# Decoder layer with causal attention, spatial gating and memory attention branches

A Trainium2 kernel in Tile, and a series of changes to it. Each change is traced through the code, then its result is given.

The kernel streams 176 weight chunks of `[P, 2, 1024]` through three `raw` slots and splits each half into a rounded `hi` part and a remainder `lo`, four slots each, so that products run as `F32R` matmuls with correction terms. `feed(i)` emits loads up to chunk i+3 and splits up to chunk i+1, and `next_chunk` hands the chunks out strictly in the order of the list `chunks`. `tokens_out` and `channels_out` accumulate in five `acc` PSUM banks, while attention and mixing steps use three `aux` banks. Those steps are queued in `pending`, and each `tick()` between projections emits one step of every queued item; the last step of an item writes rows of `yhl[b]`, which `gated_branch(b)` then multiplies by the branch weights, gates and sums into `macc`. The framework derives semaphores from the order of reads and writes in the code, and a tile's slot is freed once all its accessors are done.

## The inputs

The reference program's inputs, by name, type and shape:

~~~text
x: float32 [1, 256, 2048]
mem: float32 [1, 256, 2048]
w_in: float32 [2048, 15360]
w_mem_k: float32 [2048, 1024]
w_mem_v: float32 [2048, 1024]
w_s: float32 [8, 128, 128]
b_s: float32 [8, 128]
ln_v_g: float32 [1024]
ln_v_b: float32 [1024]
w_branch_attn: float32 [1024, 2048]
w_branch_sgu: float32 [1024, 2048]
w_branch_mem: float32 [1024, 2048]
w_out: float32 [2048, 2048]
ln_g: float32 [2048]
ln_b: float32 [2048]
~~~

## The kernel

This version passes the check below.

~~~python
from contextlib import ExitStack
import concourse.bass as bass
import concourse.tile as tile
from concourse import mybir
from concourse.masks import make_identity
from concourse._compat import with_exitstack
F32 = mybir.dt.float32
F32R = mybir.dt.float32r
AF = mybir.ActivationFunctionType
ALU = mybir.AluOpType
AX = mybir.AxisListType
P = 128
D = 2048
S = 256
W = 1024
KT = D // P
NH = 8
MH = 4
ALPHA = 2.0 ** 0.25
EPS = 1e-5
MASKED = -3.0e38
@with_exitstack
def decoder_layer(ctx, tc, xT, memT, x_tok, w_vg, w_va, w_mv, w_ug, w_zg, w_za, w_qk, w_mk, w_zc,
                  w_qc, w_gate, w_br, w_o, w_sT, b_s, lnv_g, lnv_b, ln_g, ln_b, out):
    nc = tc.nc
    const = ctx.enter_context(tc.tile_pool(name="const", bufs=1))
    big = ctx.enter_context(tc.tile_pool(name="big", bufs=1))
    wts = ctx.enter_context(tc.tile_pool(name="wts", bufs=1))
    act = ctx.enter_context(tc.tile_pool(name="act", bufs=1))
    work = ctx.enter_context(tc.tile_pool(name="work", bufs=2))
    acc = ctx.enter_context(tc.tile_pool(name="acc", bufs=5, space=bass.MemoryType.PSUM))
    aux = ctx.enter_context(tc.tile_pool(name="aux", bufs=3, space=bass.MemoryType.PSUM))
    def split(hi, lo, v):
        nc.scalar.activation(hi, v, AF.Copy)
        nc.vector.tensor_tensor(lo, v, hi.bitcast(F32), op=ALU.subtract)
    AHEAD_LOAD, AHEAD_SPLIT = 3, 1
    chunks = []
    raw, parts = {}, {}
    ptr = {"load": 0, "split": 0}
    def load_chunk(i):
        t = wts.tile([P, 2, 1024], F32, tag="raw", name=f"raw{i}", bufs=3)
        raw[i] = t
        nc.sync.dma_start(t, chunks[i])
    def split_chunk(i):
        parts[i] = []
        for h in range(2):
            hi = wts.tile([P, 1024], F32R, tag="hi", name=f"hi{i}_{h}", bufs=4)
            lo = wts.tile([P, 1024], F32R, tag="lo", name=f"lo{i}_{h}", bufs=4)
            split(hi, lo, raw[i][:, h])
            parts[i].append((hi, lo))
        del raw[i]
    def feed(i):
        while ptr["load"] < min(len(chunks), i + AHEAD_LOAD + 1):
            load_chunk(ptr["load"])
            ptr["load"] += 1
        while ptr["split"] < min(len(chunks), i + AHEAD_SPLIT + 1):
            split_chunk(ptr["split"])
            ptr["split"] += 1
        return parts.pop(i)
    used = [0]
    def next_chunk():
        i = used[0]
        used[0] += 1
        return feed(i)
    for kp in range(8):
        chunks.append(w_vg[kp])
    for w in (w_ug, w_zg):
        for j in range(8):
            chunks.append(w[j])
    def gates_before(m):
        return range(3) if m == 0 else range(2 * m + 1, min(2 * m + 3, 16))
    def gate_chunks(b):
        for m in range(8):
            for n in gates_before(m):
                chunks.append(w_gate[b * 16 + n])
            chunks.append(w_br[b * 8 + m])
    gate_chunks(1)
    for kp in range(8):
        chunks.append(w_va[kp])
    for j in range(8):
        chunks.append(w_za[j])
    for j in range(16):
        chunks.append(w_qk[j])
    gate_chunks(0)
    for kp in range(8):
        chunks.append(w_mv[kp])
    for w in (w_mk, w_zc, w_qc):
        for j in range(8):
            chunks.append(w[j])
    gate_chunks(2)
    for j in range(16):
        chunks.append(w_o[j])
    chunks = [c.rearrange("p (h f) -> p h f", h=2) for c in chunks]
    pending = []
    def tick():
        for item in list(pending):
            item.pop(0)()
            if not item:
                pending.remove(item)
    def flush():
        while pending:
            tick()
    def new_acc(name):
        return acc.tile([P, 512], F32, tag="acc", name=name)
    def tokens_out(xhl, load_x, name):
        ps = [[new_acc(f"{name}{t}{n}") for n in range(2)] for t in range(2)]
        for kp in range(8):
            if load_x is not None:
                load_x(kp)
            halves = next_chunk()
            for kk in range(2):
                k = 2 * kp + kk
                hi, lo = halves[kk]
                for t in range(2):
                    xh = xhl[:, k, t * P:(t + 1) * P]
                    xl = xhl[:, k, S + t * P:S + (t + 1) * P]
                    for n in range(2):
                        nc.tensor.matmul(ps[t][n], xh, hi[:, n * 512:(n + 1) * 512], start=(k == 0), stop=False)
                    for n in range(2):
                        nc.tensor.matmul(ps[t][n], xh, lo[:, n * 512:(n + 1) * 512], start=False, stop=False)
                    for n in range(2):
                        nc.tensor.matmul(ps[t][n], xl, hi[:, n * 512:(n + 1) * 512], start=False,
                                         stop=(k == KT - 1))
        return ps
    def channels_mm(ps, xhl, k, hi, lo, first, last):
        nc.tensor.matmul(ps, hi, xhl[:, k, :], start=first, stop=False)
        nc.tensor.matmul(ps[:, S:2 * S], lo, xhl[:, k, 0:S], start=False, stop=last)
    def channels_out(xhl, name):
        halves = next_chunk()
        ps = new_acc(name)
        for k in range(KT):
            hi, lo = halves[k // 8]
            c = (k % 8) * P
            channels_mm(ps, xhl, k, hi[:, c:c + P], lo[:, c:c + P], k == 0, k == KT - 1)
        return ps
    def joined(out_ap, ps):
        lo = work.tile([P, S], F32, tag="evlo", name="evlo", bufs=2)
        nc.scalar.activation(lo, ps[:, S:2 * S], AF.Copy)
        nc.vector.tensor_tensor(out_ap, ps[:, 0:S], lo, op=ALU.add)
    def load_split_act(srcT, hl):
        def go(kp):
            t = wts.tile([P, 2, S], F32, tag="xraw", name=f"xraw{kp}", bufs=3)
            nc.scalar.dma_start(t, srcT[:, 2 * kp:2 * kp + 2, :])
            split(hl[:, 2 * kp:2 * kp + 2, 0:S], hl[:, 2 * kp:2 * kp + 2, S:2 * S], t)
        return go
    def rstd_of(mv, n, name):
        v = work.tile([P, n], F32, tag="rs_v", name=f"{name}v")
        r = work.tile([P, n], F32, tag="rs_r", name=f"{name}r")
        t = work.tile([P, n], F32, tag="rs_t", name=f"{name}t")
        nc.vector.tensor_scalar(v, mv[:, :, 1], EPS, None, op0=ALU.add)
        nc.scalar.activation(r, v, AF.Sqrt)
        nc.vector.reciprocal(r, r)
        nc.vector.tensor_tensor(t, r, r, op=ALU.mult)
        nc.vector.tensor_tensor(t, t, v, op=ALU.mult)
        nc.vector.tensor_scalar(t, t, -0.5, 1.5, op0=ALU.mult, op1=ALU.add)
        nc.vector.tensor_tensor(r, r, t, op=ALU.mult)
        return r
    xhl = big.tile([P, KT, 2 * S], F32R, tag="hl", name="xhl", bufs=2)
    vps = tokens_out(xhl, load_split_act(xT, xhl), "vg")
    ident = const.tile([P, P], F32, name="ident")
    make_identity(nc, ident)
    mask = const.tile([P, 384], F32, name="mask")
    nc.gpsimd.memset(mask, 0.0)
    for c0 in (0, 256):
        nc.gpsimd.affine_select(out=mask[:, c0:c0 + P], in_=mask[:, c0:c0 + P], compare_op=ALU.is_ge,
                                fill=MASKED, base=0, pattern=[[-1, P]], channel_multiplier=1)
    lnv = big.tile([P, 2, W], F32, tag="macc", name="lnv")
    nc.gpsimd.dma_start(lnv[:, 0], lnv_g.partition_broadcast(P))
    nc.gpsimd.dma_start(lnv[:, 1], lnv_b.partition_broadcast(P))
    bsw = act.tile([P, 2, W], F32, tag="act8", name="bsw", bufs=3)
    nc.gpsimd.dma_start(bsw[:, 0], b_s.partition_broadcast(P))
    nc.gpsimd.dma_start(bsw[:, 1], w_sT)
    ws_m = bsw[:, 1].rearrange("p (g t) -> p g t", g=NH)
    nc.gpsimd.affine_select(out=ws_m, in_=ws_m, compare_op=ALU.is_ge,
                            fill=0.0, base=0, pattern=[[0, NH], [1, P]], channel_multiplier=-1)
    vg = act.tile([P, 2, W], F32, tag="act8", name="vg", bufs=3)
    vst = work.tile([P, 2, 2, 6], F32, tag="vst", name="vst")
    vmv = work.tile([P, 2, 2], F32, tag="vmv", name="vmv")
    for t in range(2):
        for n in range(2):
            nc.scalar.activation(vg[:, t, n * 512:(n + 1) * 512], vps[t][n], AF.Gelu_apprx_tanh)
            nc.vector.bn_stats(vst[:, t, n], vg[:, t, n * 512:(n + 1) * 512])
        nc.vector.bn_aggr(vmv[:, t], vst[:, t].rearrange("p a b -> p (a b)"))
    vr = rstd_of(vmv, 2, "vg")
    for t in range(2):
        nc.vector.tensor_scalar(vg[:, t], vg[:, t], vmv[:, t, 0:1], vr[:, t:t + 1], op0=ALU.subtract, op1=ALU.mult)
        nc.vector.tensor_tensor(vg[:, t], vg[:, t], lnv[:, 0], op=ALU.mult)
        nc.vector.tensor_tensor(vg[:, t], vg[:, t], lnv[:, 1], op=ALU.add)
    gu = act.tile([P, NH, S], F32, tag="act8", name="gu", bufs=3)
    for j in range(8):
        ps = channels_out(xhl, f"u{j}")
        joined(gu[:, j], ps)
        nc.scalar.activation(gu[:, j], gu[:, j], AF.Gelu_apprx_tanh)
        tick()
    yhl = {}
    def new_y(b):
        yhl[b] = big.tile([P, NH, 2 * S], F32R, tag="y", name=f"yhl{b}")
    def put_y(b, j, y):
        split(yhl[b][:, j, 0:S], yhl[b][:, j, S:2 * S], y)
    new_y(1)
    def sgu_mix(j, z):
        def go():
            ps = aux.tile([P, 2, P], F32, tag="aux", name=f"mix{j}")
            for c in range(2):
                nc.tensor.matmul(ps[:, c], vg[:, c, j * P:(j + 1) * P], ws_m[:, j], start=(c == 0), stop=(c == 1),
                                 skip_group_check=True)
            m = work.tile([P, 2, P], F32, tag="t256", name=f"m{j}", bufs=4)
            nc.vector.tensor_tensor(m, ps, bsw[:, 0, j * P:(j + 1) * P][:, None, :].to_broadcast([P, 2, P]),
                                    op=ALU.add)
            m2 = m.rearrange("p c t -> p (c t)")
            nc.vector.tensor_tensor(m2, m2, gu[:, j], op=ALU.mult)
            nc.vector.tensor_tensor(m2, m2, z, op=ALU.mult)
            put_y(1, j, m2)
        return go
    def silu_tile(xs, j, name, dst=None):
        ps = channels_out(xs, f"{name}{j}")
        z = work.tile([P, S], F32, tag="gate", name=f"{name}z{j}", bufs=4) if dst is None else dst
        joined(z, ps)
        nc.scalar.activation(z, z, AF.Silu)
        return z
    for j in range(8):
        z = silu_tile(xhl, j, "zg")
        tick()
        pending.append([sgu_mix(j, z)])
    macc = big.tile([P, KT, S], F32, tag="macc", name="macc")
    order = {1: 0, 0: 1, 2: 2}
    mhl = [None]
    def gated_branch(b):
        sg = {}
        for m in range(8):
            for n in gates_before(m):
                ps = channels_out(xhl, f"g{b}_{n}")
                g = work.tile([P, S], F32, tag="gate", name=f"sg{b}_{n}", bufs=4)
                joined(g, ps)
                nc.scalar.activation(g, g, AF.Sigmoid)
                sg[n] = g
                tick()
            halves = next_chunk()
            for i in range(2):
                n = 2 * m + i
                hi, lo = halves[i]
                ps = new_acc(f"b{b}_{n}")
                for k in range(8):
                    channels_mm(ps, yhl[b], k, hi[:, k * P:(k + 1) * P], lo[:, k * P:(k + 1) * P], k == 0, k == 7)
                br = work.tile([P, S], F32, tag="t256", name=f"br{b}_{n}", bufs=4)
                joined(br, ps)
                if order[b] == 0:
                    nc.vector.tensor_tensor(macc[:, n], br, sg[n], op=ALU.mult)
                else:
                    nc.vector.tensor_tensor(br, br, sg[n], op=ALU.mult)
                    nc.vector.tensor_tensor(macc[:, n], macc[:, n], br, op=ALU.add)
                if order[b] == 2:
                    split(mhl[0][:, n, 0:S], mhl[0][:, n, S:2 * S], macc[:, n])
    gated_branch(1)
    flush()
    vps = tokens_out(xhl, None, "va")
    va = act.tile([P, 2, W], F32, tag="act8", name="va", bufs=3)
    for t in range(2):
        for n in range(2):
            eng = nc.scalar if n else nc.vector
            dst = va[:, t, n * 512:(n + 1) * 512]
            if n:
                nc.scalar.activation(dst, vps[t][n], AF.Copy)
            else:
                nc.vector.tensor_copy(dst, vps[t][n])
    sza = act.tile([P, NH, S], F32, tag="act8", name="sza", bufs=3)
    for j in range(8):
        silu_tile(xhl, j, "za", sza[:, j])
        tick()
    new_y(0)
    SC = float(P) ** -0.5
    def moba_head(h, q, k):
        st = {}
        def scores():
            ps = aux.tile([P, 384], F32, tag="aux", name=f"s{h}")
            nc.tensor.matmul(ps[:, 0:P], q[:, 0:P], k[:, 0:P], start=True, stop=False, skip_group_check=True)
            nc.tensor.matmul(ps[:, P:384], q[:, P:S], k, start=False, stop=True, skip_group_check=True)
            p = work.tile([P, 384], F32, tag="prob", name=f"p{h}")
            nc.vector.scalar_tensor_tensor(p, ps, SC, mask, op0=ALU.mult, op1=ALU.add)
            mx = work.tile([P, 2], F32, tag="mx", name=f"mx{h}")
            sm = work.tile([P, 2], F32, tag="sm", name=f"sm{h}")
            for i, sl in enumerate((slice(0, P), slice(P, 384))):
                nc.vector.tensor_reduce(mx[:, i:i + 1], p[:, sl], axis=AX.X, op=ALU.max, negate=True)
            for i, sl in enumerate((slice(0, P), slice(P, 384))):
                nc.scalar.activation(p[:, sl], p[:, sl], AF.Exp, bias=mx[:, i:i + 1], scale=1.0,
                                     accum_out=sm[:, i:i + 1])
            nc.vector.reciprocal(sm, sm)
            for i, sl in enumerate((slice(0, P), slice(P, 384))):
                nc.vector.tensor_scalar(p[:, sl], p[:, sl], sm[:, i:i + 1], None, op0=ALU.mult)
            st["p"] = p
        def transposes():
            ps = aux.tile([P, 384], F32, tag="aux", name=f"pt{h}")
            for i in range(3):
                nc.tensor.transpose(ps[:, i * P:(i + 1) * P], st["p"][:, i * P:(i + 1) * P], ident)
            pt = work.tile([P, 384], F32, tag="probT", name=f"ptT{h}")
            nc.scalar.activation(pt, ps, AF.Copy)
            st["pt"] = pt
        def values():
            pt = st["pt"]
            ps = aux.tile([P, S], F32, tag="aux", name=f"o{h}")
            c = slice(h * P, (h + 1) * P)
            nc.tensor.matmul(ps, va[:, 0, c], pt[:, 0:S], start=True, stop=False)
            nc.tensor.matmul(ps[:, P:S], va[:, 1, c], pt[:, S:384], start=False, stop=True)
            y = work.tile([P, S], F32, tag="t256", name=f"ya{h}", bufs=4)
            nc.vector.tensor_tensor(y, ps, sza[:, h], op=ALU.mult)
            put_y(0, h, y)
        return [scores, transposes, values]
    for h in range(8):
        ps = channels_out(xhl, f"q{h}")
        q = work.tile([P, S], F32, tag="qk", name=f"qT{h}", bufs=4)
        joined(q, ps)
        tick()
        ps = channels_out(xhl, f"k{h}")
        k = work.tile([P, S], F32, tag="qk", name=f"kT{h}", bufs=4)
        joined(k, ps)
        tick()
        pending.append(moba_head(h, q, k))
    gated_branch(0)
    flush()
    memhl = big.tile([P, KT, 2 * S], F32R, tag="hl", name="memhl", bufs=2)
    vps = tokens_out(memhl, load_split_act(memT, memhl), "mv")
    mv = act.tile([P, 2, W], F32, tag="act8", name="mv", bufs=3)
    for t in range(2):
        nc.vector.tensor_copy(mv[:, t, 0:512], vps[t][0])
        nc.scalar.activation(mv[:, t, 512:1024], vps[t][1], AF.Copy)
    mk = act.tile([P, NH, S], F32, tag="act8", name="mk", bufs=3)
    for j in range(8):
        ps = channels_out(memhl, f"mk{j}")
        joined(mk[:, j], ps)
        tick()
    szc = act.tile([P, NH, S], F32, tag="act8", name="szc", bufs=3)
    for j in range(8):
        silu_tile(xhl, j, "zc", szc[:, j])
        tick()
    new_y(2)
    MSC = float(2 * P) ** -0.5
    def mem_head(h, q):
        st = {}
        def scores():
            ps = aux.tile([P, 2, S], F32, tag="aux", name=f"ms{h}")
            for t in range(2):
                for kk in range(2):
                    nc.tensor.matmul(ps[:, t], q[kk][:, t * P:(t + 1) * P], mk[:, 2 * h + kk],
                                     start=(t == 0 and kk == 0), stop=(t == 1 and kk == 1), skip_group_check=True)
            mx = work.tile([P, 2], F32, tag="mx", name=f"mmx{h}")
            sm = work.tile([P, 2], F32, tag="sm", name=f"msm{h}")
            nc.vector.tensor_reduce(mx, ps, axis=AX.X, op=ALU.max)
            nc.vector.tensor_scalar(mx, mx, -MSC, None, op0=ALU.mult)
            p = work.tile([P, 2, S], F32, tag="prob", name=f"mp{h}")
            for t in range(2):
                nc.scalar.activation(p[:, t], ps[:, t], AF.Exp, bias=mx[:, t:t + 1], scale=MSC,
                                     accum_out=sm[:, t:t + 1])
            nc.vector.reciprocal(sm, sm)
            for t in range(2):
                nc.vector.tensor_scalar(p[:, t], p[:, t], sm[:, t:t + 1], None, op0=ALU.mult)
            st["p"] = p
        def transposes():
            ps = aux.tile([P, 2, S], F32, tag="aux", name=f"mpt{h}")
            for mi in range(2):
                for t in range(2):
                    nc.tensor.transpose(ps[:, mi, t * P:(t + 1) * P], st["p"][:, t, mi * P:(mi + 1) * P], ident)
            pt = work.tile([P, 2, S], F32, tag="probT", name=f"mptT{h}")
            nc.scalar.activation(pt, ps, AF.Copy)
            st["pt"] = pt
        def values():
            pt = st["pt"]
            ps = aux.tile([P, 2, S], F32, tag="aux", name=f"mo{h}")
            for dt in range(2):
                c = slice((2 * h + dt) * P, (2 * h + dt + 1) * P)
                for mi in range(2):
                    nc.tensor.matmul(ps[:, dt], mv[:, mi, c], pt[:, mi], start=(dt == 0 and mi == 0),
                                     stop=(dt == 1 and mi == 1), skip_group_check=True)
            for dt in range(2):
                y = work.tile([P, S], F32, tag="t256", name=f"yc{h}_{dt}", bufs=4)
                nc.vector.tensor_tensor(y, ps[:, dt], szc[:, 2 * h + dt], op=ALU.mult)
                put_y(2, 2 * h + dt, y)
        return [scores, transposes, values]
    for h in range(MH):
        q = []
        for kk in range(2):
            ps = channels_out(xhl, f"qc{h}_{kk}")
            q.append(work.tile([P, S], F32, tag="qk", name=f"qc{h}_{kk}", bufs=4))
            joined(q[kk], ps)
            tick()
        pending.append(mem_head(h, q))
    mhl[0] = big.tile([P, KT, 2 * S], F32R, tag="hl", name="mhl", bufs=2)
    gated_branch(2)
    flush()
    xres = big.tile([P, 2, D], F32, tag="y", name="xres")
    nc.scalar.dma_start(xres, x_tok.rearrange("t p d -> p t d"))
    g_bc = act.tile([P, D], F32, tag="act8", name="g_bc", bufs=3)
    nc.scalar.dma_start(g_bc, ln_g.partition_broadcast(P))
    b_bc = act.tile([P, D], F32, tag="act8", name="b_bc", bufs=3)
    nc.scalar.dma_start(b_bc, ln_b.partition_broadcast(P))
    fst = work.tile([P, 2, 4, 6], F32, tag="fst", name="fst")
    for n in range(4):
        ps = [new_acc(f"o{n}_{t}") for t in range(2)]
        for kq in range(4):
            halves = next_chunk()
            for kk in range(4):
                k = 4 * kq + kk
                hi, lo = halves[kk // 2]
                c = slice((kk % 2) * 512, (kk % 2 + 1) * 512)
                for t in range(2):
                    mh = mhl[0][:, k, t * P:(t + 1) * P]
                    ml = mhl[0][:, k, S + t * P:S + (t + 1) * P]
                    nc.tensor.matmul(ps[t], mh, hi[:, c], start=(k == 0), stop=False)
                    nc.tensor.matmul(ps[t], mh, lo[:, c], start=False, stop=False)
                    nc.tensor.matmul(ps[t], ml, hi[:, c], start=False, stop=(k == KT - 1))
        for t in range(2):
            r = xres[:, t, n * 512:(n + 1) * 512]
            nc.vector.scalar_tensor_tensor(r, r, ALPHA, ps[t], op0=ALU.mult, op1=ALU.add)
            nc.vector.bn_stats(fst[:, t, n], r)
    for t in range(2):
        mv2 = work.tile([P, 1, 2], F32, tag="fmv", name=f"fmv{t}")
        nc.vector.bn_aggr(mv2[:, 0], fst[:, t].rearrange("p a b -> p (a b)"))
        rs = rstd_of(mv2, 1, f"f{t}")
        for n in range(4):
            c = slice(n * 512, (n + 1) * 512)
            r = xres[:, t, c]
            nc.vector.tensor_scalar(r, r, mv2[:, 0, 0:1], rs[:, 0:1], op0=ALU.subtract, op1=ALU.mult)
            nc.vector.tensor_tensor(r, r, g_bc[:, c], op=ALU.mult)
            nc.vector.tensor_tensor(r, r, b_bc[:, c], op=ALU.add)
            nc.sync.dma_start(out[t, :, c], r)
_ARGS = ['xT', 'memT', 'x_tok', 'w_vg', 'w_va', 'w_mv', 'w_ug', 'w_zg', 'w_za', 'w_qk', 'w_mk', 'w_zc',
         'w_qc', 'w_gate', 'w_br', 'w_o', 'w_sT', 'b_s', 'lnv_g', 'lnv_b', 'ln_g', 'ln_b']
def _layout(inputs):
    import numpy as np
    a = {n: np.asarray(v) for n, v in inputs.items()}
    def act_t(v):
        return v[0].T.reshape(KT, P, S).transpose(1, 0, 2)
    def stat(w):
        k, n = w.shape
        return w.reshape(k // P, P, n // P, P).transpose(2, 1, 0, 3).reshape(n // P, P, k)
    def mov(w):
        return w.reshape(8, 2, P, W).transpose(0, 2, 1, 3).reshape(8, P, 2 * W)
    w_in = a["w_in"]
    col = lambda i, n=W: w_in[:, i * W:i * W + n]
    q, k = stat(col(0)), stat(col(1))
    br = [a[n].reshape(8, P, 8, 2, P).transpose(2, 1, 3, 0, 4).reshape(8, P, 2 * W)
          for n in ("w_branch_attn", "w_branch_sgu", "w_branch_mem")]
    return {
        "xT": act_t(a["x"]),
        "memT": act_t(a["mem"]),
        "x_tok": a["x"].reshape(2, P, D),
        "w_vg": mov(col(5)),
        "w_va": mov(col(2)),
        "w_mv": mov(a["w_mem_v"]),
        "w_ug": stat(col(4)),
        "w_zg": stat(col(6)),
        "w_za": stat(col(3)),
        "w_qk": np.stack([q, k], 1).reshape(16, P, D),
        "w_mk": stat(a["w_mem_k"]),
        "w_zc": stat(col(8)),
        "w_qc": stat(col(7)),
        "w_gate": stat(w_in[:, 9 * W:]),
        "w_br": np.concatenate(br, 0),
        "w_o": a["w_out"].reshape(4, 4, P, 4, 512).transpose(3, 0, 2, 1, 4).reshape(16, P, D),
        "w_sT": a["w_s"].transpose(2, 0, 1).reshape(P, W),
        "b_s": a["b_s"].reshape(W),
        "lnv_g": a["ln_v_g"],
        "lnv_b": a["ln_v_b"],
        "ln_g": a["ln_g"],
        "ln_b": a["ln_b"],
    }
def kernel(**inputs):
    import numpy as _np
    import concourse.bacc as _bacc
    import concourse.tile as _tile
    from concourse import mybir as _mybir
    from concourse.bass_utils import run_bass_kernel_spmd as _run
    nc = _bacc.Bacc("TRN2", target_bir_lowering=False, num_devices=1)
    laid = _layout(inputs)
    arrays, args = {}, []
    for name in _ARGS:
        v = _np.ascontiguousarray(laid[name])
        arrays[f"in_{name}_dram"] = v
        args.append(nc.dram_tensor(f"in_{name}_dram", v.shape, _mybir.dt.from_np(v.dtype), kind="ExternalInput").ap())
    args.append(nc.dram_tensor("out_0_dram", (2, P, D), F32, kind="ExternalOutput").ap())
    with _tile.TileContext(nc) as tc:
        decoder_layer(tc, *args)
    r = _run(nc, [arrays], core_ids=[0])
    return _np.asarray(r.results[0]["out_0_dram"]).reshape(1, S, D)
~~~

## The check

Each version is built for the chip and then run in the instruction-level simulator with its race detector on. The run must end, and the outputs must be finite and agree with the reference within bounds. A version can fail by a data race (a PSUM bank conflict among them), a semaphore race, a deadlock, NaN or inf, wrong values, a read of memory that it has not written, or a refusal by the build. The simulator fills memory that was never written with NaN and refuses most reads of bytes that still belong to an earlier tile. Tile gives a tile its slot at its first write; tiles of one tag take their slots in the order in which the code first writes them, while other ready work may be reordered; a deadlock over slots is found when the kernel is built.

## Change 1, to the kernel above

~~~diff
--- before.py
+++ after.py
@@ -140,8 +140,13 @@
     def load_split_act(srcT, hl):
         def go(kp):
             t = wts.tile([P, 2, S], F32, tag="xraw", name=f"xraw{kp}", bufs=3)
-            nc.scalar.dma_start(t, srcT[:, 2 * kp:2 * kp + 2, :])
-            split(hl[:, 2 * kp:2 * kp + 2, 0:S], hl[:, 2 * kp:2 * kp + 2, S:2 * S], t)
+            if kp == 0:
+                for kk in range(2):
+                    nc.sync.dma_start(t[:, kk], srcT[:, kk, :])
+                    split(hl[:, kk, 0:S], hl[:, kk, S:2 * S], t[:, kk])
+            else:
+                nc.sync.dma_start(t, srcT[:, 2 * kp:2 * kp + 2, :])
+                split(hl[:, 2 * kp:2 * kp + 2, 0:S], hl[:, 2 * kp:2 * kp + 2, S:2 * S], t)
         return go
     def rstd_of(mv, n, name):
         v = work.tile([P, n], F32, tag="rs_v", name=f"{name}v")
@@ -477,7 +482,7 @@
         arrays[f"in_{name}_dram"] = v
         args.append(nc.dram_tensor(f"in_{name}_dram", v.shape, _mybir.dt.from_np(v.dtype), kind="ExternalInput").ap())
     args.append(nc.dram_tensor("out_0_dram", (2, P, D), F32, kind="ExternalOutput").ap())
-    with _tile.TileContext(nc) as tc:
+    with _tile.TileContext(nc, schedule_with_timeline_sim=True) as tc:
         decoder_layer(tc, *args)
     r = _run(nc, [arrays], core_ids=[0])
     return _np.asarray(r.results[0]["out_0_dram"]).reshape(1, S, D)
~~~

The activation loads in `load_split_act` move from the scalar queue to the sync queue, with the first pair loaded and split one row block at a time, and the `TileContext` is built with `schedule_with_timeline_sim=True`. Two things are to be checked: whether the `xraw` and `raw` loads sharing the sync queue can always obtain their slots, and whether every part of `hl` is split from bytes already loaded.

In `go(kp)` each `xraw` load is followed by its split before `next_chunk()` is called, so `xraw{kp}` needs the slot of `xraw{kp-3}`, whose reader stands three trips earlier. `feed(0)` emits loads 0 to 3; `raw3` needs the slot of `raw0`, freed by `split_chunk(0)`, which needs only chunk 0 and unused `hi` and `lo` slots. Later, `raw{i}` waits for the split of chunk i-3, that split for the `hi` and `lo` slots of chunk i-5, and the matmuls of chunk i-5 for activation pair i-5, whose load is emitted before `raw{i}`. In the memory call pair kp goes with chunk 104+kp, and the differences are the same. Every wait points to an earlier load, and the scheduling flag leaves these dependencies as they are.

For `kp == 0` the two trips load `t[:, kk]` and split that same row into `hl[:, kk, 0:S]` and `hl[:, kk, S:2 * S]`. The other seven trips take rows `2 * kp:2 * kp + 2`. All 16 rows are written, each split behind the load of exactly the bytes it reads.

Verdict: it passes the check.

Result: the version passed the check.

## Change 2, on top of change 1

~~~diff
--- before.py
+++ after.py
@@ -40,13 +40,18 @@
     def load_chunk(i):
         t = wts.tile([P, 2, 1024], F32, tag="raw", name=f"raw{i}", bufs=3)
         raw[i] = t
-        nc.sync.dma_start(t, chunks[i])
+        if i > 0:
+            nc.sync.dma_start(t, chunks[i])
     def split_chunk(i):
         parts[i] = []
         for h in range(2):
             hi = wts.tile([P, 1024], F32R, tag="hi", name=f"hi{i}_{h}", bufs=4)
             lo = wts.tile([P, 1024], F32R, tag="lo", name=f"lo{i}_{h}", bufs=4)
-            split(hi, lo, raw[i][:, h])
+            for c in range(0, 1024, 512 if i == 0 else 1024):
+                e = slice(c, c + (512 if i == 0 else 1024))
+                if i == 0:
+                    nc.sync.dma_start(raw[i][:, h, e], chunks[i][:, h, e])
+                split(hi[:, e], lo[:, e], raw[i][:, h, e])
             parts[i].append((hi, lo))
         del raw[i]
     def feed(i):
~~~

The load of chunk 0 moves out of `load_chunk` into `split_chunk`, where it is issued in 512-column pieces, each followed by its split. Two things are to be checked: whether the four pieces cover all of `raw0`, `hi` and `lo` before the matmuls read them, and whether the order of first writes among `raw0` to `raw3` lets each obtain one of the three `raw` slots.

For chunk 0, `c` takes 0 and 512 for each of the two halves, so four loads fill the 2 x 1024 columns of `raw0`. Each is followed by a `split` of the same slice `e`, and the matmuls come after `parts[0]` is complete. The coverage is whole.

`feed(0)` first runs `load_chunk` for 0 to 3. With `if i > 0:`, chunk 0 only gets a tile object there, while `raw1`, `raw2` and `raw3` receive their first writes and take all three `raw` slots. `raw0` is first written afterwards, in `split_chunk(0)`, as the fourth tile of the tag.

A slot comes free when `raw1` has been read by `split_chunk(1)`. That split first writes `hi1_0`, and tiles of tag `hi` are first written in code order: `hi0_0`, `hi0_1`, `hi1_0`. `hi0_0` is written from `raw0`. So `raw0` waits for `raw1` to be released, that release waits for `hi1_0`, `hi1_0` waits for `hi0_0`, and `hi0_0` waits for `raw0`. `raw2` and `raw3` are released by still later splits.

Verdict: it deadlocks.

Result: the version deadlocked.

~~~text
DeadlockException: Deadlock detected!
Tile raw0_88 (needed by I-97, InstDMACopy from kernel.py::53) is waiting for a slot of tag 'raw' of pool 'wts' (bufs=3); all of that tag's slots are held by raw1_89, raw2_91, raw3_93.
If the tiles on a line above must be live at the same time, raise bufs= for their tag or give some of them another tag.
  line 490, in kernel: with _tile.TileContext(nc, schedule_with_timeline_sim=True) as tc:
~~~

## Change 3, to the kernel above

~~~diff
--- before.py
+++ after.py
@@ -245,9 +245,9 @@
                 br = work.tile([P, S], F32, tag="t256", name=f"br{b}_{n}", bufs=4)
                 joined(br, ps)
                 if order[b] == 0:
-                    nc.vector.tensor_tensor(macc[:, n], br, sg[n], op=ALU.mult)
+                    nc.vector.tensor_tensor(macc[:, n], br, sg[i], op=ALU.mult)
                 else:
-                    nc.vector.tensor_tensor(br, br, sg[n], op=ALU.mult)
+                    nc.vector.tensor_tensor(br, br, sg[i], op=ALU.mult)
                     nc.vector.tensor_tensor(macc[:, n], macc[:, n], br, op=ALU.add)
                 if order[b] == 2:
                     split(mhl[0][:, n, 0:S], mhl[0][:, n, S:2 * S], macc[:, n])
~~~

The gate operand in the two multiplies of `gated_branch` is looked up as `sg[i]` in place of `sg[n]`. Two things are to be checked: whether the key `i` selects the gate that belongs to column tile `n` for every `m`, and whether the `gate` tile selected still owns its slot among the four when the multiply reads it.

`sg` is a dictionary filled by `sg[n] = g` with n from 0 to 15, and `i` takes only 0 and 1 while `n = 2 * m + i`. At `m` = 0 the two keys agree. At `m` = 1 the tiles 2 and 3 are multiplied by `sg[0]` and `sg[1]`, the gates of column tiles 0 and 1, and the same two gates are used up to `m` = 7. In each of the three branches 14 of the 16 column tiles receive the wrong gate.

On slots, gates 0 and 1 now have readers up to `m` = 7, so each keeps its `gate` slot until then. Gates 2 to 15 are touched only by `joined` and the Sigmoid and pass one after another through the other two slots. Every read therefore meets live, written bytes, and no slot wait is circular.

The damage is in the numbers. `macc` sums the mis-gated products, `mhl[0]` is split from it, and the last projection contracts over all 16 `k` tiles, so the errors reach every column of `out`.

Verdict: it gives wrong values.

Result: the version gave wrong values.

~~~text
output 0 (1, 256, 2048): relative error 5.092e-01 (under 2e-2 is asked for); farthest at (0, 21, 1396): -44.621559143066406 for 13.23826789855957
~~~

## Change 4, to the kernel above

~~~diff
--- before.py
+++ after.py
@@ -40,13 +40,18 @@
     def load_chunk(i):
         t = wts.tile([P, 2, 1024], F32, tag="raw", name=f"raw{i}", bufs=3)
         raw[i] = t
-        nc.sync.dma_start(t, chunks[i])
+        if i > 0:
+            nc.sync.dma_start(t, chunks[i])
     def split_chunk(i):
         parts[i] = []
         for h in range(2):
             hi = wts.tile([P, 1024], F32R, tag="hi", name=f"hi{i}_{h}", bufs=4)
             lo = wts.tile([P, 1024], F32R, tag="lo", name=f"lo{i}_{h}", bufs=4)
-            split(hi, lo, raw[i][:, h])
+            for c in range(0, 1024, 512 if i == 0 else 1024):
+                e = slice(c, c + (512 if i == 0 else 1024))
+                if i == 0:
+                    nc.sync.dma_start(raw[i][:, h, e], chunks[i][:, h, e])
+                split(hi[:, e], lo[:, e], raw[i][:, h, e])
             parts[i].append((hi, lo))
         del raw[i]
     def feed(i):
~~~

Chunk 0 is no longer loaded in `load_chunk`; `split_chunk` loads it in 512-column pieces and splits each piece after its load. Two things are to be checked: whether `raw0` can obtain one of the three `raw` slots at the point where its first write now stands, and whether the pieces of `raw0`, `hi` and `lo` together cover the full chunk.

With `if i > 0:` in `load_chunk`, the call for chunk 0 creates `raw0` and writes nothing. `feed(0)` goes on to `load_chunk(1)`, `load_chunk(2)` and `load_chunk(3)` before any split, so the first writes of the tag stand in the order `raw1`, `raw2`, `raw3`, `raw0`. The first three occupy all three slots, and the load in `split_chunk(0)` needs a fourth.

The earliest release is that of `raw1`, after `split_chunk(1)` has read it. That split must first write `hi1_0`, which in its tag comes after `hi0_0` and `hi0_1`. Those are written by the split of chunk 0, whose input is `raw0`. The circle is closed: `raw0` needs the slot of `raw1`, `raw1` needs `hi1_0`, `hi1_0` needs `hi0_0`, and `hi0_0` needs `raw0`. `raw2` and `raw3` depend on splits further on.

The pieces themselves are complete: two values of `c` in each of two halves give four slices of 512, all 2048 columns of `raw0`, with `hi` and `lo` written over the same slices.

Verdict: it deadlocks.

Result: the version deadlocked.

~~~text
DeadlockException: Deadlock detected!
Tile raw0_85 (needed by I-94, InstDMACopy from kernel.py::53) is waiting for a slot of tag 'raw' of pool 'wts' (bufs=3); all of that tag's slots are held by raw1_86, raw2_88, raw3_90.
If the tiles on a line above must be live at the same time, raise bufs= for their tag or give some of them another tag.
  line 485, in kernel: with _tile.TileContext(nc) as tc:
~~~

## Change 5, to the kernel above

~~~diff
--- before.py
+++ after.py
@@ -46,13 +46,17 @@
         for h in range(2):
             hi = wts.tile([P, 1024], F32R, tag="hi", name=f"hi{i}_{h}", bufs=4)
             lo = wts.tile([P, 1024], F32R, tag="lo", name=f"lo{i}_{h}", bufs=4)
-            split(hi, lo, raw[i][:, h])
+            step = 512 if i == 0 else 1024
+            for c in range(0, 1024, step):
+                split(hi[:, c:c + step], lo[:, c:c + step], raw[i][:, h, c:c + step])
             parts[i].append((hi, lo))
         del raw[i]
-    def feed(i):
-        while ptr["load"] < min(len(chunks), i + AHEAD_LOAD + 1):
+    def load_ahead(i):
+        while ptr["load"] < min(len(chunks), i + 1):
             load_chunk(ptr["load"])
             ptr["load"] += 1
+    def feed(i):
+        load_ahead(i + AHEAD_LOAD)
         while ptr["split"] < min(len(chunks), i + AHEAD_SPLIT + 1):
             split_chunk(ptr["split"])
             ptr["split"] += 1
~~~

The split of chunk 0 is done in two 512-column pieces per half, and the load loop of `feed` is moved into a function `load_ahead`. Two things are to be checked: whether `load_ahead(i + AHEAD_LOAD)` issues the same loads in the same order as the loop it replaces, and whether the pieces written to `hi` and `lo` cover all 1024 columns.

The old loop ran while `ptr["load"]` was below `min(len(chunks), i + AHEAD_LOAD + 1)`. `load_ahead(i + AHEAD_LOAD)` binds its own `i` to that sum and compares with `min(len(chunks), i + 1)`, which is the same bound. `feed(0)` therefore still loads chunks 0, 1, 2 and 3 in that order, and each later call adds one until all 176 are loaded. `raw0` is first written before `raw1`, `raw2` and `raw3`, so it holds a slot from the start, and `raw3` waits only for `split_chunk(0)`, which needs `raw0` and unused `hi` and `lo` slots.

For chunk 0 `step` is 512 and `c` takes 0 and 512, giving columns 0 to 511 and 512 to 1023; for the rest `step` is 1024 and one piece covers the half. `hi`, `lo` and `raw[i][:, h]` are cut by the same slice. Within a piece the vector subtract reads the `hi` slice that the scalar copy just wrote, and the matmuls read the tiles after both pieces.

Verdict: it passes the check.

Result: the version passed the check.

## Change 6, on top of change 5

~~~diff
--- before.py
+++ after.py
@@ -36,10 +36,24 @@
     AHEAD_LOAD, AHEAD_SPLIT = 3, 1
     chunks = []
     raw, parts = {}, {}
+    act_src, act_raw = {}, []
     ptr = {"load": 0, "split": 0}
     def load_chunk(i):
+        if i in act_src:
+            src, kp = act_src[i]
+            xt = wts.tile([P, 2, S], F32, tag="xraw", name=f"xraw{i}", bufs=3)
+            act_raw.append(xt)
+            src = src[:, 2 * kp:2 * kp + 2, :]
         t = wts.tile([P, 2, 1024], F32, tag="raw", name=f"raw{i}", bufs=3)
         raw[i] = t
+        if i == 0:
+            for kk in range(2):
+                nc.sync.dma_start(xt[:, kk], src[:, kk])
+                for c in (slice(0, 512), slice(512, 1024)):
+                    nc.sync.dma_start(t[:, kk, c], chunks[i][:, kk, c])
+            return
+        if i in act_src:
+            nc.sync.dma_start(xt, src)
         nc.sync.dma_start(t, chunks[i])
     def split_chunk(i):
         parts[i] = []
@@ -67,6 +81,7 @@
         used[0] += 1
         return feed(i)
     for kp in range(8):
+        act_src[len(chunks)] = (xT, kp)
         chunks.append(w_vg[kp])
     for w in (w_ug, w_zg):
         for j in range(8):
@@ -87,6 +102,7 @@
         chunks.append(w_qk[j])
     gate_chunks(0)
     for kp in range(8):
+        act_src[len(chunks)] = (memT, kp)
         chunks.append(w_mv[kp])
     for w in (w_mk, w_zc, w_qc):
         for j in range(8):
@@ -106,11 +122,12 @@
             tick()
     def new_acc(name):
         return acc.tile([P, 512], F32, tag="acc", name=name)
-    def tokens_out(xhl, load_x, name):
+    def tokens_out(xhl, prepare, name):
         ps = [[new_acc(f"{name}{t}{n}") for n in range(2)] for t in range(2)]
         for kp in range(8):
-            if load_x is not None:
-                load_x(kp)
+            if prepare is not None:
+                load_ahead(0)
+                prepare(kp)
             halves = next_chunk()
             for kk in range(2):
                 k = 2 * kp + kk
@@ -141,11 +158,13 @@
         lo = work.tile([P, S], F32, tag="evlo", name="evlo", bufs=2)
         nc.scalar.activation(lo, ps[:, S:2 * S], AF.Copy)
         nc.vector.tensor_tensor(out_ap, ps[:, 0:S], lo, op=ALU.add)
-    def load_split_act(srcT, hl):
+    def split_act(hl):
         def go(kp):
-            t = wts.tile([P, 2, S], F32, tag="xraw", name=f"xraw{kp}", bufs=3)
-            nc.scalar.dma_start(t, srcT[:, 2 * kp:2 * kp + 2, :])
-            split(hl[:, 2 * kp:2 * kp + 2, 0:S], hl[:, 2 * kp:2 * kp + 2, S:2 * S], t)
+            t = act_raw.pop(0)
+            step = 1 if used[0] == 0 else 2
+            for c in range(0, 2, step):
+                k = slice(2 * kp + c, 2 * kp + c + step)
+                split(hl[:, k, 0:S], hl[:, k, S:2 * S], t[:, c:c + step])
         return go
     def rstd_of(mv, n, name):
         v = work.tile([P, n], F32, tag="rs_v", name=f"{name}v")
@@ -160,7 +179,7 @@
         nc.vector.tensor_tensor(r, r, t, op=ALU.mult)
         return r
     xhl = big.tile([P, KT, 2 * S], F32R, tag="hl", name="xhl", bufs=2)
-    vps = tokens_out(xhl, load_split_act(xT, xhl), "vg")
+    vps = tokens_out(xhl, split_act(xhl), "vg")
     ident = const.tile([P, P], F32, name="ident")
     make_identity(nc, ident)
     mask = const.tile([P, 384], F32, name="mask")
@@ -322,7 +341,7 @@
     gated_branch(0)
     flush()
     memhl = big.tile([P, KT, 2 * S], F32R, tag="hl", name="memhl", bufs=2)
-    vps = tokens_out(memhl, load_split_act(memT, memhl), "mv")
+    vps = tokens_out(memhl, split_act(memhl), "mv")
     mv = act.tile([P, 2, W], F32, tag="act8", name="mv", bufs=3)
     for t in range(2):
         nc.vector.tensor_copy(mv[:, t, 0:512], vps[t][0])
~~~

The activation loads move into `load_chunk` on the sync queue, keyed by `act_src`, and `split_act` takes the loaded tiles from `act_raw`; chunk 0 and its activations load in pieces. Two things are to be checked: whether `act_raw.pop(0)` yields the tile for the current `kp` in both `tokens_out` calls, and whether loads running ahead can always obtain one of the three `xraw` slots.

`act_src` has the keys 0 to 7 for `xT` and 104 to 111 for `memT`, since 104 chunks precede `w_mv`. `load_chunk` appends one tile per key in ascending order. At the first `kp` = 0, `load_ahead(0)` has loaded chunk 0 alone, so the pop gives its tile; `feed(0)` then appends those of chunks 1 to 3, and trip `kp` pops that of chunk `kp`. Eight appends meet eight pops. By the second call `feed(101)` to `feed(103)` have appended chunks 104 to 106, and trip `kp` pops 104+kp.

`feed(kp)` emits the activation load three chunks ahead, after `prepare(kp)` has emitted the split that frees the current tile. Three `xraw` tiles then want slots, and three exist. `raw{i}` waits for the split of chunk i-3, which waits for matmuls of chunk i-5 and so for activation pair i-5, all loaded earlier on the sync queue.

Chunk 0's pieces are two rows of `xt` and, for each row, columns 0 to 511 and 512 to 1023 of `t`, which is everything.

Verdict: it passes the check.

Result: the version passed the check.

## Change 7, to the kernel above

~~~diff
--- before.py
+++ after.py
@@ -46,7 +46,11 @@
         for h in range(2):
             hi = wts.tile([P, 1024], F32R, tag="hi", name=f"hi{i}_{h}", bufs=4)
             lo = wts.tile([P, 1024], F32R, tag="lo", name=f"lo{i}_{h}", bufs=4)
-            split(hi, lo, raw[i][:, h])
+            for c in range(0, 1024, 512 if i == 0 else 1024):
+                e = slice(c, c + (512 if i == 0 else 1024))
+                if i == 0:
+                    nc.sync.dma_start(raw[i][:, h, e], chunks[i][:, h, e])
+                split(hi[:, e], lo[:, e], raw[i][:, h, e])
             parts[i].append((hi, lo))
         del raw[i]
     def feed(i):
~~~

`split_chunk` gains a second load of chunk 0 in 512-column pieces, each followed by its split, while the full load in `load_chunk` remains. Two things are to be checked: whether the reloads of `raw0` can issue when the load of `raw3` needs the slot `raw0` holds, and whether each split reads `raw0` only after both writes to its piece have landed.

`load_chunk(0)` still writes `raw0` first, so `raw0`, `raw1` and `raw2` hold the three slots, and `raw3` must wait until every accessor of `raw0` is done. Those accessors now include four reloads in `split_chunk(0)`, which stand after the load of `raw3` in the code and use the same sync queue. The reloads are not first writes and need no slot. First writes of a tag keep their code order, while other ready work may be reordered; the load of `raw3` is not ready until a slot is free, so the ready reloads are placed ahead of it. They need `raw0`'s full load, the splits need unused `hi0` and `lo0` slots, and then `raw0` is released to `raw3`.

Each reload overwrites bytes of the full load, a write after a write on one tile, so it waits for that load's completion semaphore. The Trainium skill's page "DMA: Bandwidth & Descriptors" states that the full increment means the data has landed. The split of slice `e` depends on the reload of the same slice. Both writes carry the same bytes of chunk 0, and the four slices cover it.

Verdict: it passes the check.

Result: the version passed the check.

## Change 8, on top of change 6

~~~diff
--- before.py
+++ after.py
@@ -500,7 +500,7 @@
         arrays[f"in_{name}_dram"] = v
         args.append(nc.dram_tensor(f"in_{name}_dram", v.shape, _mybir.dt.from_np(v.dtype), kind="ExternalInput").ap())
     args.append(nc.dram_tensor("out_0_dram", (2, P, D), F32, kind="ExternalOutput").ap())
-    with _tile.TileContext(nc) as tc:
+    with _tile.TileContext(nc, schedule_with_timeline_sim=True) as tc:
         decoder_layer(tc, *args)
     r = _run(nc, [arrays], core_ids=[0])
     return _np.asarray(r.results[0]["out_0_dram"]).reshape(1, S, D)
~~~

The `TileContext` is built with `schedule_with_timeline_sim=True`, and the kernel body is unchanged. Two things are to be checked: whether the `xraw`, `raw`, `hi` and `lo` tiles can all obtain their slots under the order the scheduler then chooses, and whether matmuls sharing one `aux` bank still run with the `start=True` matmul first.

Each chunk uses one of three `raw` slots and two of the four slots in each of `hi` and `lo`. `raw{i}` waits for the split of chunk i-3, which waits for the matmuls of chunk i-5 to free their halves. An activation tile waits for the split of the third activation tile before it, emitted by `prepare` before the `feed` that loads ahead. First writes inside a tag keep code order under any schedule, so every wait points to a lower chunk number and no circle can form among these tags, whatever ready work is moved.

In `sgu_mix` the matmul with `c == 0` carries `start`, and the one with `c == 1` writes other columns of the same bank. The `scores` and `values` steps of both kinds of head likewise put `start` on their first matmul alone. Each `aux` tile has a bank to itself, and two accesses to one bank of one tile are serialized in code order, so the `start=True` matmul stays first. By the Trainium skill's page "PSUM — Partial Sum Buffer" it clears the bits of the whole bank, so a later matmul overwrites fresh columns and adds onto written ones.

Verdict: it passes the check.

Result: the version passed the check.

## Change 9, on top of change 6

~~~diff
--- before.py
+++ after.py
@@ -33,6 +33,7 @@
     def split(hi, lo, v):
         nc.scalar.activation(hi, v, AF.Copy)
         nc.vector.tensor_tensor(lo, v, hi.bitcast(F32), op=ALU.subtract)
+    WARM = 8
     AHEAD_LOAD, AHEAD_SPLIT = 3, 1
     chunks = []
     raw, parts = {}, {}
@@ -158,8 +159,10 @@
         lo = work.tile([P, S], F32, tag="evlo", name="evlo", bufs=2)
         nc.scalar.activation(lo, ps[:, S:2 * S], AF.Copy)
         nc.vector.tensor_tensor(out_ap, ps[:, 0:S], lo, op=ALU.add)
-    def split_act(hl):
+    def split_act(hl, also={}):
         def go(kp):
+            if kp in also:
+                also[kp]()
             t = act_raw.pop(0)
             step = 1 if used[0] == 0 else 2
             for c in range(0, 2, step):
@@ -178,8 +181,11 @@
         nc.vector.tensor_scalar(t, t, -0.5, 1.5, op0=ALU.mult, op1=ALU.add)
         nc.vector.tensor_tensor(r, r, t, op=ALU.mult)
         return r
-    xhl = big.tile([P, KT, 2 * S], F32R, tag="hl", name="xhl", bufs=2)
-    vps = tokens_out(xhl, split_act(xhl), "vg")
+    zero = const.tile([P, P], F32, name="zero")
+    nc.vector.memset(zero, 0.0)
+    warm = aux.tile([P, P], F32, tag="aux", name="warm")
+    for i in range(WARM):
+        nc.tensor.matmul(warm, zero, zero, start=True, stop=True)
     ident = const.tile([P, P], F32, name="ident")
     make_identity(nc, ident)
     mask = const.tile([P, 384], F32, name="mask")
@@ -188,14 +194,17 @@
         nc.gpsimd.affine_select(out=mask[:, c0:c0 + P], in_=mask[:, c0:c0 + P], compare_op=ALU.is_ge,
                                 fill=MASKED, base=0, pattern=[[-1, P]], channel_multiplier=1)
     lnv = big.tile([P, 2, W], F32, tag="macc", name="lnv")
-    nc.gpsimd.dma_start(lnv[:, 0], lnv_g.partition_broadcast(P))
-    nc.gpsimd.dma_start(lnv[:, 1], lnv_b.partition_broadcast(P))
     bsw = act.tile([P, 2, W], F32, tag="act8", name="bsw", bufs=3)
-    nc.gpsimd.dma_start(bsw[:, 0], b_s.partition_broadcast(P))
-    nc.gpsimd.dma_start(bsw[:, 1], w_sT)
     ws_m = bsw[:, 1].rearrange("p (g t) -> p g t", g=NH)
-    nc.gpsimd.affine_select(out=ws_m, in_=ws_m, compare_op=ALU.is_ge,
-                            fill=0.0, base=0, pattern=[[0, NH], [1, P]], channel_multiplier=-1)
+    def load_sgu():
+        nc.sync.dma_start(lnv[:, 0], lnv_g.partition_broadcast(P))
+        nc.sync.dma_start(lnv[:, 1], lnv_b.partition_broadcast(P))
+        nc.sync.dma_start(bsw[:, 0], b_s.partition_broadcast(P))
+        nc.sync.dma_start(bsw[:, 1], w_sT)
+        nc.gpsimd.affine_select(out=ws_m, in_=ws_m, compare_op=ALU.is_ge,
+                                fill=0.0, base=0, pattern=[[0, NH], [1, P]], channel_multiplier=-1)
+    xhl = big.tile([P, KT, 2 * S], F32R, tag="hl", name="xhl", bufs=2)
+    vps = tokens_out(xhl, split_act(xhl, {4: load_sgu}), "vg")
     vg = act.tile([P, 2, W], F32, tag="act8", name="vg", bufs=3)
     vst = work.tile([P, 2, 2, 6], F32, tag="vst", name="vst")
     vmv = work.tile([P, 2, 2], F32, tag="vmv", name="vmv")
@@ -500,7 +509,7 @@
         arrays[f"in_{name}_dram"] = v
         args.append(nc.dram_tensor(f"in_{name}_dram", v.shape, _mybir.dt.from_np(v.dtype), kind="ExternalInput").ap())
     args.append(nc.dram_tensor("out_0_dram", (2, P, D), F32, kind="ExternalOutput").ap())
-    with _tile.TileContext(nc) as tc:
+    with _tile.TileContext(nc, schedule_with_timeline_sim=True) as tc:
         decoder_layer(tc, *args)
     r = _run(nc, [arrays], core_ids=[0])
     return _np.asarray(r.results[0]["out_0_dram"]).reshape(1, S, D)
~~~

Eight warm-up matmuls on a zero tile are added, constant setup moves ahead of the first `tokens_out`, the `lnv` and `bsw` loads move to `load_sgu` at `kp` 4 on the sync queue, and timeline scheduling is enabled. Two things are to be checked: whether `zero` and `warm` fit in SBUF and the `aux` slots, and whether `lnv` and `bsw` are filled before their readers.

Per partition `big` takes 96 KiB, `wts` 62, `act` 24 and the six large tags of `work` 22, together 204 KiB. `ident`, `mask` and `zero` add 2.5 KiB, and the nine small `work` tags, padded to 32 bytes and doubled, add 1 KiB. The sum of 207.5 KiB is within the 208 KiB usable by the Trainium skill's page "SBUF — State Buffer". `warm` is 512 bytes in one of three `aux` banks; its eight matmuls read `zero` after the memset, and with no reader the slot is free after the eighth, before the mixing steps need it.

`split_act` calls `load_sgu` at `kp` 4 of the first call only, the default `also={}` serving the second. It emits two loads of `lnv`, two of `bsw` and the `affine_select` on `ws_m`. The normalisation reading `lnv` and `sgu_mix` reading `bsw` stand after `tokens_out`, so they depend on these writes. `lnv` is the first tile of `macc` and `bsw` is still first written before `vg` in `act8`, so neither load waits for a slot. Timeline scheduling keeps these dependencies.

Verdict: it passes the check.

Result: the version passed the check.

## Change 10, to the kernel above

~~~diff
--- before.py
+++ after.py
@@ -226,14 +226,14 @@
     order = {1: 0, 0: 1, 2: 2}
     mhl = [None]
     def gated_branch(b):
-        sg = {}
         for m in range(8):
-            for n in gates_before(m):
+            sg = []
+            for n in (2 * m, 2 * m + 1):
                 ps = channels_out(xhl, f"g{b}_{n}")
                 g = work.tile([P, S], F32, tag="gate", name=f"sg{b}_{n}", bufs=4)
                 joined(g, ps)
                 nc.scalar.activation(g, g, AF.Sigmoid)
-                sg[n] = g
+                sg.append(g)
                 tick()
             halves = next_chunk()
             for i in range(2):
@@ -245,9 +245,9 @@
                 br = work.tile([P, S], F32, tag="t256", name=f"br{b}_{n}", bufs=4)
                 joined(br, ps)
                 if order[b] == 0:
-                    nc.vector.tensor_tensor(macc[:, n], br, sg[n], op=ALU.mult)
+                    nc.vector.tensor_tensor(macc[:, n], br, sg[i], op=ALU.mult)
                 else:
-                    nc.vector.tensor_tensor(br, br, sg[n], op=ALU.mult)
+                    nc.vector.tensor_tensor(br, br, sg[i], op=ALU.mult)
                     nc.vector.tensor_tensor(macc[:, n], macc[:, n], br, op=ALU.add)
                 if order[b] == 2:
                     split(mhl[0][:, n, 0:S], mhl[0][:, n, S:2 * S], macc[:, n])
~~~

`gated_branch` computes gates `2 * m` and `2 * m + 1` before each branch step and keeps them in a list, while `gates_before` and `gate_chunks` stay as they are. Two things are to be checked: whether every `pending` step that writes `yhl[b]` is emitted before the branch matmuls read it, and whether each `next_chunk` call receives the weights its consumer expects.

`tick()` emits one step of every pending item. After the attention loop head 6 has `values` left and head 7 has `scores`, `transposes` and `values`. In `gated_branch(0)` the tuple `(2 * m, 2 * m + 1)` gives two ticks before the first branch step, which emit `values` of head 6 with `scores` of head 7, then `transposes` of head 7. The matmuls with `k` = 7 then read `yhl[0][:, 7, :]`, which `put_y(0, h, y)` for head 7 has not written. Tag `y` has one slot, so those bytes are still those of `yhl[1]`, and the read is refused.

The second place is also broken. `gate_chunks` still lists gates 0, 1 and 2 before the first branch chunk, so the third `next_chunk` hands gate 2's weights to the branch matmuls, from `gated_branch(1)` on. All chunks have one shape and each branch still consumes 24, so this only alters values, which are compared at the end. `sgu_mix` needs one tick, so branch 1 reads written rows, and the run stops in branch 0 before any comparison.

Verdict: it reads memory that it has not written, or goes out of bounds.

Result: the version read memory that it had not written, or went out of bounds.

~~~text
RuntimeError: Attempt to read data for sbuf tensor yhl0_3141 (id: 461) accessed memory that's potentially conflicting with
  - yhl1_825 (line 197, id: 121)
~~~
